# A change to a kernel

A Trainium2 kernel in Tile for eight cores. Each change is traced through the code before it is run; then its result is given, and at the end why.

## The inputs

From the reference program:

~~~python
D_MODEL = 1024
BATCH = 1
SEQ = 1024
DEPTH = 1
HEAD_DIM = 64
NSA_HEADS = 8
NSA_KV_HEADS = 2
SWA_HEADS = 8
SWA_KV_HEADS = 2
CMP_BLOCK = 32
CMP_STRIDE = 16
CMP_HIDDEN = 256
SLC_BLOCK = 64
N_SELECT = 16
NSA_WINDOW = 512
SWA_WINDOW = 128
Q_BLOCK = 128
RMS_EPS = 1e-6
NEG = -1e30
BIG = 1e30
NSA_WIDTH = NSA_HEADS * HEAD_DIM
SWA_WIDTH = SWA_HEADS * HEAD_DIM
KV_NSA = NSA_KV_HEADS * HEAD_DIM
KV_SWA = SWA_KV_HEADS * HEAD_DIM
SPLIT_SIZES = (NSA_WIDTH, 2 * KV_NSA, 2 * KV_NSA, 2 * KV_NSA, 3 * NSA_HEADS, NSA_WIDTH,
               SWA_WIDTH, 2 * KV_SWA, SWA_WIDTH, 2 * D_MODEL)
D_IN = sum(SPLIT_SIZES)
kernel_name = 'hybrid_nsa_swa_sink_gated_block'
_drawn_inputs = setup_float32
def setup_float32(seed: int = 0) -> dict:
    key = jax.random.key(0)
    ks = jax.random.split(key, 20)
    D, L, dh = D_MODEL, DEPTH, HEAD_DIM
    nrm = lambda k, shape, fan: jax.random.normal(k, shape, jnp.float32) * (fan ** -0.5)
    return {
        'x': jax.random.normal(ks[0], (BATCH, SEQ, D), jnp.float32),
        'c': jax.random.normal(ks[1], (BATCH, D), jnp.float32),
        'w_ada': nrm(ks[2], (L, D, 3 * D), D) * 0.5,
        'b_ada': 0.01 * jax.random.normal(ks[3], (L, 3 * D), jnp.float32),
        'g_pre': 1.0 + 0.05 * jax.random.normal(ks[4], (L, D), jnp.float32),
        'g_post': 1.0 + 0.05 * jax.random.normal(ks[5], (L, D), jnp.float32),
        'w_in': nrm(ks[6], (L, D, D_IN), D),
        'pe_cmp_k': 0.02 * jax.random.normal(ks[7], (L, CMP_BLOCK, dh), jnp.float32),
        'pe_cmp_v': 0.02 * jax.random.normal(ks[8], (L, CMP_BLOCK, dh), jnp.float32),
        'w_cmp_k1': nrm(ks[9], (L, CMP_BLOCK * dh, CMP_HIDDEN), CMP_BLOCK * dh),
        'w_cmp_k2': nrm(ks[10], (L, CMP_HIDDEN, dh), CMP_HIDDEN),
        'w_cmp_v1': nrm(ks[11], (L, CMP_BLOCK * dh, CMP_HIDDEN), CMP_BLOCK * dh),
        'w_cmp_v2': nrm(ks[12], (L, CMP_HIDDEN, dh), CMP_HIDDEN),
        'w_o_nsa': nrm(ks[13], (L, NSA_WIDTH, D), NSA_WIDTH),
        'w_o_swa': nrm(ks[14], (L, SWA_WIDTH, D), SWA_WIDTH),
        'w_out': nrm(ks[15], (L, D, D), D),
        'sinks': jax.random.normal(ks[16], (L, SWA_HEADS), jnp.float32),
    }
def setup_float32(seed=0):
    import zlib
    import numpy as np
    out = dict(_drawn_inputs(seed))
    spreads = {}
    factors = {'b_ada': 4.259, 'pe_cmp_k': 64.0, 'pe_cmp_v': 8.0}
    for name, (base, spread) in spreads.items():
        noise = np.random.default_rng([zlib.crc32(name.encode()), seed]).standard_normal(out[name].shape)
        drawn = base * np.exp(spread * noise) if base else spread * noise
        out[name] = __import__('jax').numpy.asarray(drawn.astype(out[name].dtype))
    for name, factor in factors.items():
        out[name] = (out[name] * factor).astype(out[name].dtype)
    return out
def setup_inputs():
    return {k: jnp.asarray(v).astype(jnp.bfloat16) for k, v in setup_float32(0).items()}
~~~

## The kernel

This version passes the check below. Parts that the changes do not touch are left out, as marked.

~~~python
import functools
import ml_dtypes
import numpy as np
import concourse.bass as bass
from concourse import mybir
from concourse.kernels.custom_comms.operand import DstId
from concourse.libnrt import get_dma_mask_from_physical, logical_to_physical_core_id
BF = mybir.dt.bfloat16
F32 = mybir.dt.float32
ACT = mybir.ActivationFunctionType
ALU = mybir.AluOpType
AX = mybir.AxisListType
N = 8
S = 1024
D = 1024
P = 128
DH = 64
NCB = 63
NEG = -1e30
EPS = 1e-6
KA = 100
SINK = 64
# ... lines 23 to 29 left out
def _const_tables():
    i = np.arange(P)
    ident = np.eye(P)
# ... lines 33 to 40 left out
    c1 = np.concatenate([ident, 32.0 * ident, ones, diag_s, far_s, cm_s], 1)
# ... lines 42 to 55 left out
        for kind, row in ((1, 0), (2, 1), (3, 3)):
# ... lines 57 to 75 left out
def _masks(me, cores, per):
    order = sorted(range(len(cores)), key=lambda t: bin(get_dma_mask_from_physical(me, cores[t])).count("1"))
    taken, out = 0, [0] * len(cores)
    for t in order:
        free = get_dma_mask_from_physical(me, cores[t]) & ~taken
        mine = [e for e in range(16) if free >> e & 1][:per]
        assert len(mine) == per
        out[t] = sum(1 << e for e in mine)
        taken |= out[t]
    return out
def kernel(tc, ins, outs):
# ... lines 87 to 90 left out
    c1_d = nc.inline_tensor(c1_np, name="tab_c1")
    cmt_d = nc.inline_tensor(cmt_np, name="tab_cmt")
    aug_d = nc.inline_tensor(_aug_tables(), name="tab_aug")
# ... lines 94 to 96 left out
    ) as psA, tc.psum_pool(name="pso", bufs=2) as psO:
        def T(name, shape, dt=BF):
            return sb.tile(shape, dt, name=name)
        def bank():
            return psA.tile([P, 512], F32, name="bank", tag="bank")
        def tileO():
            return psO.tile([P, 512], F32, name="op", tag="op")
        xn_mine = T("xn_mine", [P, 4, 8, P])
        xn_all = T("xn_all", [P, 8, 8, P])
        mod_mine = T("mod_mine", [P, 2], F32)
        mod_all = T("mod_all", [P, 8, 2], F32)
        gate_mine = T("gate_mine", [P, 1], F32)
        gate_all = T("gate_all", [P, 8, 1], F32)
# ... lines 110 to 130 stand in the diff
                    dma_engine_mask=mask,
                    pieces=[
                        ([src], [bass.Dst(dst, rid=to.rid, pnc=to.pnc, write_sem=sem.sem)]) for src, dst in pieces
                    ],
                )
            def exchange(build, local=None):
                for arm in tc.SwitchCoreId([ET.Pool], n=512):
                    r, cores, me = _chip(arm)
                    tr = build(arm, r, cores, me)
                    if tr:
                        cc.remote_dma_fused(tr, local_sem=local)
            x_h = T("x_h", [P, 4, D])
            xv = ins["x"][0].rearrange("(t p) d -> p t d", p=P)
            cT = T("cT", [P, 8])
            bT = T("bT", [P, 3])
            gpre = T("gpre", [P, 8])
            epsd = T("epsd", [P, 2], F32)
            nc.vector.memset(epsd[:, 0:1], EPS * D)
            nc.vector.memset(epsd[:, 1:2], EPS)
            warm = T("warm", [P, 1], F32)
            c1 = T("c1", list(c1_np.shape))
            w_ada = T("w_ada", [P, 8, 384])
            wav = ins["w_ada"][0].rearrange("(k p) c -> p k c", p=P)
# ... lines 154 to 157 left out
            nc.sync.dma_start(out=x_h[:, 1:2, :], in_=xv[:, 1:2, :])
            nc.sync.dma_start(out=x_h[:, 2:4, :], in_=xv[:, 2:4, :])
            pid = nc.sync.partition_id()
            nc.sync.dma_start(out=w_ada[:, :, 0:256], in_=wav[:, :, bass.ds(pid * 256, 256)])
            nc.sync.dma_start(out=bT[:, 0:2], in_=ins["b_ada"][0, bass.ds(pid * 256, 256)].rearrange("(j p) -> p j", p=P))
            ident = c1[:, 0:128]
            ident32 = c1[:, 128:256]
            ones = c1[:, 256:384]
# ... lines 166 to 173 stand in the diff
            br = pid % 4
            gr = pid // 4
            kcol = 512 + br * 256 + (br // 3) * 1048 + gr * 64
            wload(0, 64, kcol)
            wload(64, 64, kcol + 128)
# ... lines 179 to 188 stand in the diff
            nc.gpsimd.memset(vc[0:NCB, 64:65], 1.0)
# ... lines 190 to 196 stand in the diff
                if i % 2 == 0:
                    junk = wk.tile([P, D], BF, name="junk", bufs=1)
                    nc.scalar.activation(out=junk[:], in_=xt, func=ACT.Square, accum_out=ss[:])
                else:
                    junk2 = wk.tile([P, D], BF, name="junk2", bufs=1)
                    nc.vector.scalar_tensor_tensor(
                        out=junk2[:], in0=xt, scalar=1.0, in1=xt, op0=ALU.mult, op1=ALU.mult, accum_out=ss[:]
                    )
# ... lines 205 to 209 left out
                for h in range(2):
# ... lines 211 to 214 left out
                    dst = xn_mine[:, i, 4 * h : 4 * h + 4, :].rearrange("p k r -> p (k r)")
                    if h:
                        nc.scalar.copy(out=dst, in_=tp[:])
                    else:
                        nc.vector.tensor_copy(out=dst, in_=tp[:])
                def send_xn(arm, r, cores, me):
                    pair = [cores[r], cores[r ^ 1]]
                    m = _masks(me, pair, 8)
                    src = xn_mine[:, i].rearrange("p k s -> p (k s)")
                    dst = xn_all[:, (r % 2) * 4 + i].rearrange("p k s -> p (k s)")
                    return [transfer(arm, pair[t], m[t], e0, [(src, dst)]) for t in range(2)]
                exchange(send_xn, loc)
# ... lines 227 to 233 stand in the diff
            mps = bank()
            for j in range(2):
                for k in range(8):
                    nc.tensor.matmul(
                        mps[:, j : j + 1], lhsT=w_ada[:, k, j * P : (j + 1) * P], rhs=cT[:, k : k + 1], start=k == 0, stop=k == 7
                    )
            nc.vector.tensor_tensor(out=mod_mine[:], in0=mps[:, 0:2], in1=bT[:, 0:2], op=ALU.add)
            def send_mod(arm, r, cores, me):
                m = _masks(me, cores, 2)
                return [transfer(arm, cores[t], m[t], e1, [(mod_mine[:], mod_all[:, r, :])]) for t in range(N)]
            exchange(send_mod, loc)
            norm(2)
            norm(3)
# ... lines 247 to 256 stand in the diff
            w1 = T("w1", [P, 32, 64])
            for kv, name in enumerate(("w_cmp_k1", "w_cmp_v1")):
# ... lines 259 to 269 stand in the diff
                nc.vector.tensor_scalar(
                    out=ws[:, k, 0:128], in0=w_sb[:, k, 0:128], scalar1=amul[:, k : k + 1], scalar2=None, op0=ALU.mult
                )
            pid_v = nc.vector.partition_id()
            bps = tileO()
            bc = T("bc", [P, 8], F32)
            def bias(j):
                for k in range(8):
                    nc.tensor.matmul(
# ... lines 279 to 289 stand in the diff
                for k in range(8):
                    if k == 4 and between:
                        between()
                    nc.tensor.matmul(
                        ps[:], lhsT=ws[:, k, j * P : (j + 1) * P], rhs=xn_all[:, 4 * h : 4 * h + 4, k, :], start=k == 0, stop=k == 7
                    )
                return ps
            kvT = T("kvT", [P, S])
            def values_of(h):
                vps = psO.tile([P, 4, 64], BF, name="vps", tag="op")
                for t in range(4):
                    nc.tensor.transpose(vps[:, t, :], kvT[64:128, (4 * h + t) * P : (4 * h + t + 1) * P], c1[64:128, 64:128])
                nc.vector.tensor_copy(out=vsend[:, 4 * h : 4 * h + 4, 0:64], in_=vps[:])
                def send_kv(arm, r, cores, me):
                    mates = cores[r - r % 4 : r - r % 4 + 4]
                    m = _masks(me, mates, 4)
                    b = r % 4
                    hs = slice(h * 512, (h + 1) * 512)
                    if b == 0:
                        pieces = [(kvT[:, hs], kraw[:, hs])]
                    else:
                        n = "swb"[b - 1]
                        vs = slice(4 * h, 4 * h + 4)
                        pieces = [
                            (kvT[0:64, hs], ka[n][0:64, hs]),
                            (vsend[:, vs].rearrange("p t c -> p (t c)"), va[n][:, vs].rearrange("p t c -> p (t c)")),
                        ]
# ... lines 317 to 364 stand in the diff
                nc.scalar.activation(out=qb[0:64, hs], in_=ps[64:128, :], func=ACT.Identity, scale=0.125, bias=bc[64:128, 3:4])
            zs = T("zs", [P, S])
            def z_half(h):
                ps = proj(2, h)
                thz = wk.tile([P, 512], BF, name="thz", bufs=1)
                zl = wk.tile([P, 512], BF, name="zl", bufs=1)
                nc.scalar.activation(out=thz[:], in_=ps[:], func=ACT.Tanh, scale=0.5, bias=bc[:, 4:5])
                nc.scalar.activation(out=zl[:], in_=ps[:], func=ACT.Identity, bias=bc[:, 2:3])
                nc.vector.scalar_tensor_tensor(
# ... lines 374 to 386 stand in the diff
                segs = []
                for u, (b, j, m, part) in enumerate(unit):
                    if segs and segs[-1][0] == b:
                        segs[-1][2] += 1
                        segs[-1][4].append(m)
                    else:
                        segs.append([b, u, 1, j, [m], part])
                for b, u0, n, j0, ms, _ in segs:
                    kt, _, qt = wb[b]
                    masked = [(u, m) for u, m in enumerate(ms) if m]
                    nc.tensor.matmul(
                        ps[:, u0 * P : (u0 + n) * P], lhsT=qt[0:KA, qs], rhs=kt[0:KA, j0 * P : (j0 + n) * P], start=True, stop=not masked
                    )
                    for x, (u, m) in enumerate(masked):
                        nc.tensor.matmul(
                            ps[:, (u0 + u) * P : (u0 + u + 1) * P],
                            lhsT=ident,
                            rhs=diag_s if m == "diag" else far_s,
                            start=False,
# ... lines 406 to 428 stand in the diff
                        blk += [None] * (4 - len(blk) % 4)
# ... lines 430 to 442 stand in the diff
            def scores(unit):
                ps = bank()
                for u, (i, b, j, m, _, _) in enumerate(unit):
                    qs = slice(i * P, (i + 1) * P)
                    c = slice(u * P, (u + 1) * P)
                    if b == "c":
                        nc.tensor.matmul(ps[:, c], lhsT=ident, rhs=cmt[:, qs], start=True, stop=False)
                        nc.tensor.matmul(ps[:, c], lhsT=kc[0:KA, :], rhs=qa[0:KA, qs], start=False, stop=True)
                    else:
                        kt, _, qt = wb[b]
# ... lines 453 to 469 left out
            def values(unit, pt):
                for u, (i, b, j, m, first, last) in enumerate(unit):
# ... lines 472 to 475 left out
                    if b == "c":
                        nc.tensor.matmul(op[:, 65:130], lhsT=lhsT, rhs=vc[:, 65:130], start=False, stop=True)
                        nc.tensor.matmul(op[:, 0:65], lhsT=lhsT, rhs=vc[:, 0:65], start=True, stop=True)
                        finish_a(i)
                    else:
                        o0 = {"b": 65, "w": 130, "s": 195}[b]
                        nc.tensor.matmul(
                            op[:, o0 : o0 + 65], lhsT=lhsT, rhs=wb[b][1][:, j, :], start=first, stop=last and b != "b"
                        )
# ... lines 485 to 501 stand in the diff
                on = ons.pop(i)
                tp = ops.pop(i)[:, 260:388]
                nc.tensor.matmul(tp[64:128, :], lhsT=on[:, 1, :], rhs=ident, start=True, stop=True)
                for n, b in enumerate((0, 2, 3)):
                    nc.tensor.matmul(tp[0:64, :], lhsT=on[:, b, :], rhs=ident, start=n == 0, stop=n == 2)
                nc.vector.tensor_tensor(out=ogT[:, qs], in0=tp, in1=zs[:, qs], op=ALU.mult)
            def merge(g):
                ps = bank()
# ... lines 510 to 520 left out
            def gate_row():
                cc.wait_inc(eg, 16, acquire=[gate_all[:]])
                gp = T("gp", [P, 8])
                nc.vector.tensor_tensor(out=gp[:], in0=gate_all[:].rearrange("p r j -> p (r j)"), in1=gpost[:], op=ALU.mult)
                for h in range(2):
                    ps = bank()
                    for k in range(4):
                        nc.tensor.matmul(
                            ps[:, k * P : (k + 1) * P], lhsT=gp[:, 4 * h + k : 4 * h + k + 1].to_broadcast([P, P]), rhs=ident, start=True, stop=True
                        )
                    nc.scalar.copy(out=grow[:, h * 512 : (h + 1) * 512], in_=ps[:])
# ... lines 532 to 537 stand in the diff
                for k in range(8):
                    nc.tensor.matmul(mps[:, 0:1], lhsT=w_ada[:, k, 256:384], rhs=cT[:, k : k + 1], start=k == 0, stop=k == 7)
                nc.vector.tensor_tensor(out=gate_mine[:], in0=mps[:, 0:1], in1=bT[:, 2:3], op=ALU.add)
                def send_gate(arm, r, cores, me):
# ... lines 542 to 562 stand in the diff
            hth = T("hth", [P, 64], F32)
            hsb = T("hsb", [P, 64], F32)
            nc.scalar.activation(out=hth[:, 0:NCB], in_=hps[:, 0:NCB], func=ACT.Tanh, scale=0.5, bias=hb[:, 1:2])
            nc.vector.tensor_scalar(out=hsb[:, 0:NCB], in0=hps[:, 0:NCB], scalar1=hb[:, 0:1], scalar2=None, op0=ALU.add)
            nc.vector.scalar_tensor_tensor(
                out=hid_mine[:, 0:NCB], in0=hth[:, 0:NCB], scalar=1.0, in1=hsb[:, 0:NCB], op0=ALU.add, op1=ALU.mult
            )
            def send_hid(arm, r, cores, me):
                mates = cores[r - r % 4 : r - r % 4 + 4]
                m = _masks(me, mates, 4)
                b = r % 4
                pieces = [
                    (hid_mine[64 * v : 64 * v + 64], hid[64 * (b % 2) : 64 * (b % 2) + 64, b // 2, 64 * v : 64 * v + 64])
                    for v in range(2)
# ... lines 577 to 586 stand in the diff
            woa = T("woa", [P, 4, D])
# ... lines 588 to 593 stand in the diff
            nc.sync.dma_start(out=wob[:], in_=ins["w_o_swa"][0].rearrange("(k p) d -> p k d", p=P))
            nc.sync.dma_start(out=wout[:], in_=ins["w_out"][0].rearrange("(k p) d -> p k d", p=P))
            def finish_cmp():
                cc.wait_inc(e5, 16, acquire=[hid[:]])
                kcp = bank()
                for c in range(2):
                    nc.tensor.matmul(kcp[0:64, 0:NCB], lhsT=w2[:, 0, c, :], rhs=hid[:, c, 0:NCB], start=c == 0, stop=c == 1)
# ... lines 601 to 607 stand in the diff
                    nc.tensor.matmul(
# ... lines 609 to 663 stand in the diff
            due = {}
            step = 0
# ... lines 666 to 672 stand in the diff
                    for x in unit:
# ... lines 674 to 690 stand in the diff
                        row_max_unit(i + AHEAD, u)
                    ahead = ahead[take:]
# ... lines 693 to 698 stand in the diff
                        merge(i - 6)
            drain(1)
            step += 1
            for x in list(due):
                if x < 7:
                    del due[x]
                    finish_b(x)
# ... lines 706 to 708 left out
            def send_o(arm, r, cores, me):
                m = _masks(me, cores, 2)
                pr = slice(64 * (r % 2), 64 * (r % 2) + 64)
# ... lines 712 to 723 left out
            cc.wait_inc(e3, 16, acquire=[rec_a[:], rec_b[:]])
# ... lines 725 to 781 left out
            for arm in tc.SwitchCoreId([ET.Pool, ET.SP], n=512):
                r, cores, me = _chip(arm)
                if r == 0:
# ... lines 785 to 787 left out
                    for n in range(4):
                        sl = slice(n * 256, (n + 1) * 256)
                        cc.wait_inc(e4[n], 56, acquire=[rec_o[:, :, sl]])
# ... lines 791 to 793 left out
~~~

## The check

Each version is built for the chip and then run in the instruction-level simulator with its race detector on. The run must end, and the outputs must be finite and agree with the reference within bounds. A version can fail by a data race, a semaphore race, a deadlock, NaN or inf, wrong values, a read of memory that it has not written, or a refusal by the build. The simulator fills memory that was never written with NaN and refuses most reads of bytes that still belong to an earlier tile. Tile gives a tile its slot at its first write; tiles of one tag take their slots in the order in which the code first writes them, while other ready work may be reordered; a deadlock over slots is found when the kernel is built.

## Change 1, to the kernel above

~~~diff
--- before.py
+++ after.py
@@ -110,21 +110,24 @@
         kraw = T("kraw", [P, S])
         ka = {b: T("ka_" + b, [P, S]) for b in ("s", "w", "b")}
         va = {b: T("va_" + b, [P, 8, 65]) for b in ("s", "w", "b")}
+        gi_mine = T("gi_mine", [P, 8, 4], F32)
+        gi = T("gi", [P, 8, 4], F32)
         hid_mine = T("hid_mine", [P, 64])
         hid = T("hid", [P, 2, 128])
         rec_a = T("rec_a", [P, 4, P])
         rec_b = T("rec_b", [P, 4, P])
         rec_o = T("rec_o", [P, 8, D])
-        shared = [xn_all[:], mod_all[:], gate_all[:], kraw[:], hid[:], rec_a[:], rec_b[:], rec_o[:]]
+        shared = [xn_all[:], mod_all[:], gate_all[:], gi[:], kraw[:], hid[:], rec_a[:], rec_b[:], rec_o[:]]
         shared += [ka[b][0:64, :] for b in ka] + [va[b][:] for b in va]
         def block_of(r):
             return (r % 2) * 4 + r // 2
-        with tc.collective(replica_groups=[list(range(N))], shared_outs=shared, sems=11) as cc, tc.manual_schedule(
+        with tc.collective(replica_groups=[list(range(N))], shared_outs=shared, sems=12) as cc, tc.manual_schedule(
             engines={ET.SP, ET.PE}
         ):
             e0, e1, eg, e2, e5, e3 = cc.sems[:6]
             e4 = cc.sems[6:10]
             loc = cc.sems[10]
+            eb = cc.sems[11]
             def transfer(arm, phys, mask, sem, pieces):
                 to = DstId(rid=arm.pa.rid, pnc=phys % N)
                 return bass.RemoteDMATransfer(
@@ -166,8 +169,8 @@
             diag_s = c1[:, 384:512]
             far_s = c1[:, 512:640]
             cm_s = c1[:, 640 : 640 + 8 * NCB]
-            w_sb = T("w_sb", [P, 8, 387])
-            ws = T("ws", [P, 8, 387])
+            w_sb = T("w_sb", [P, 8, 384])
+            ws = T("ws", [P, 8, 384])
             wv = w_in[0].rearrange("(k p) c -> p k c", p=P)
             def wload(c0, n, col):
                 nc.sync.dma_start(out=w_sb[:, :, c0 : c0 + n], in_=wv[:, :, bass.ds(col, n)])
@@ -179,10 +182,9 @@
             nc.sync.dma_start(out=gpre[:], in_=ins["g_pre"][0].rearrange("(k p) -> p k", p=P))
             vsend = T("vsend", [P, 8, 65])
             vc = T("vc", [P, 130])
-            cmx = T("cmx", [P, 8], F32)
             negw = T("negw", [P, 8, 68])
             kc = T("kc", [P, P])
-            gt = T("gt", [P, 8, 4], F32)
+            pm = T("pm", [P, 8, 4, 4], F32)
             nc.gpsimd.memset(vsend[:], 1.0)
             nc.gpsimd.memset(negw[:], 0.0)
             nc.gpsimd.memset(vc[:], 0.0)
@@ -190,7 +192,9 @@
             nc.gpsimd.memset(vc[SINK : SINK + 1, 129:130], 1.0)
             nc.gpsimd.memset(kc[0:64, :], 0.0)
             nc.gpsimd.memset(hid_mine[:], 0.0)
-            nc.gpsimd.memset(gt[:], 0.5)
+            nc.gpsimd.memset(gi_mine[:], 2.0)
+            nc.gpsimd.memset(pm[:], 1e29)
+            nc.gpsimd.memset(pm[:, :, 2, 0], 0.0)
             def norm(i):
                 xt = x_h[:, i, :]
                 ss = wk.tile([P, 1], F32, name="ss", bufs=4)
@@ -227,7 +231,7 @@
             wm0 = T("wm0", [P, 512])
             nc.vector.memset(wm0[:], 0.0)
             idle = bank()
-            for _ in range(12):
+            for _ in range(10):
                 nc.tensor.matmul(idle[:], lhsT=wm0[:, 0:P], rhs=wm0[:], start=True, stop=True)
             norm(0)
             norm(1)
@@ -247,10 +251,13 @@
             idle = bank()
             for _ in range(5):
                 nc.tensor.matmul(idle[:], lhsT=ident, rhs=x_h[:, 0, 0:512], start=True, stop=True)
+            nc.scalar.activation(out=warm[:], in_=xn_mine[:, 3, 7, 0:1], func=ACT.Tanh)
             nc.vector.tensor_copy(out=w_sb[:, 0, 128:130], in_=xn_mine[:, 3, 3, 126:128])
             nc.scalar.copy(out=w_sb[:, 0, 130:132], in_=xn_mine[:, 3, 7, 126:128])
             wload(128, 64, pid * 64)
             wload(192, 64, pid * 64 + 1816)
+            wg = T("wg", [P, 8, 24])
+            nc.sync.dma_start(out=wg[:], in_=wv[:, :, 1280:1304])
             pe = T("pe", [32, 128])
             nc.sync.dma_start(out=pe[:, 0:64], in_=ins["pe_cmp_k"][0])
             nc.sync.dma_start(out=pe[:, 64:128], in_=ins["pe_cmp_v"][0])
@@ -259,11 +266,21 @@
                 nc.sync.dma_start(
                     out=w1[64 * kv : 64 * kv + 64], in_=ins[name][0].rearrange("(t d) c -> d t c", t=32)
                 )
-            wg = T("wg", [P, 8, 24])
             cc.wait_inc(e1, 16, acquire=[mod_all[:]])
             mod = mod_all[:].rearrange("p r j -> p (r j)")
             amul = T("amul", [P, 8], F32)
             nc.vector.scalar_tensor_tensor(out=amul[:], in0=mod[:, 8:16], scalar=1.0, in1=gpre[:], op0=ALU.add, op1=ALU.mult)
+            hT = T("hT", [P, 8, P])
+            pid_p = nc.gpsimd.partition_id()
+            for k in range(8):
+                nc.gpsimd.tensor_scalar(
+                    out=hT[:, k, :],
+                    in0=xn_mine[:, bass.ds(pid_p // 2, 1), k, :].rearrange("p o r -> p (o r)"),
+                    scalar1=amul[:, k : k + 1],
+                    scalar2=mod[:, k : k + 1],
+                    op0=ALU.mult,
+                    op1=ALU.add,
+                )
             shf = T("shf", [P, 8])
             nc.vector.tensor_copy(out=shf[:], in_=mod[:, 0:8])
             for k in range(8):
@@ -279,11 +296,12 @@
                         bps[:, j : j + 1], lhsT=w_sb[:, k, j * P : (j + 1) * P], rhs=shf[:, k : k + 1], start=k == 0, stop=k == 7
                     )
             bias(0)
+            idle = bank()
+            for _ in range(5):
+                nc.tensor.matmul(idle[:], lhsT=ident, rhs=x_h[:, 0, 0:512], start=True, stop=True)
             nc.vector.tensor_copy(out=bc[:, 0:1], in_=bps[:, 0:1])
             for k in range(8):
-                nc.vector.tensor_scalar(
-                    out=ws[:, k, 128:256], in0=w_sb[:, k, 128:256], scalar1=amul[:, k : k + 1], scalar2=None, op0=ALU.mult
-                )
+                nc.scalar.mul(out=ws[:, k, 128:256], in_=w_sb[:, k, 128:256], mul=amul[:, k : k + 1])
             cc.wait_inc(e0, 64, acquire=[xn_all[:]])
             def proj(j, h, between=None):
                 ps = bank()
@@ -317,48 +335,38 @@
                     return [transfer(arm, mates[t], m[t], e2, pieces) for t in range(4)]
                 exchange(send_kv, loc)
             def kv_out(h, ps):
-                m = h * 512 + 256
-                nc.vector.tensor_scalar(out=kvT[:, m - 256 : m], in0=ps[:, 0:256], scalar1=bc[:, 0:1], scalar2=None, op0=ALU.add)
-                nc.scalar.activation(out=kvT[:, m : m + 256], in_=ps[:, 256:512], func=ACT.Identity, bias=bc[:, 0:1])
+                m = h * 512 + (256 if h else 512)
+                nc.vector.tensor_scalar(
+                    out=kvT[:, h * 512 : m], in0=ps[:, 0 : m - h * 512], scalar1=bc[:, 0:1], scalar2=None, op0=ALU.add
+                )
+                if h:
+                    nc.scalar.activation(out=kvT[:, m : m + 256], in_=ps[:, 256:512], func=ACT.Identity, bias=bc[:, 0:1])
             kv_out(0, proj(0, 0))
             kv_out(1, proj(0, 1, lambda: values_of(0)))
             bias(1)
-            values_of(1)
             nc.vector.tensor_scalar(out=bc[:, 3:4], in0=bps[:, 1:2], scalar1=0.125, scalar2=None, op0=ALU.mult)
-            gpost = T("gpost", [P, 8])
+            peT = T("peT", [P, 32])
+            hps = bank()
+            hb = T("hb", [P, 2], F32)
+            def hidden(col, n, rhs):
+                for t in range(32):
+                    for kv in range(2):
+                        pr = slice(64 * kv, 64 * kv + 64)
+                        nc.tensor.matmul(hps[pr, col : col + n], lhsT=w1[pr, t, :], rhs=rhs(pr, t), start=t == 0, stop=t == 31)
+            def positions():
+                pps = psO.tile([P, 32], BF, name="pps", tag="op")
+                nc.tensor.transpose(pps[:], pe[:], c1[0:32, 0:32])
+                nc.vector.tensor_copy(out=peT[:], in_=pps[:])
+                hidden(64, 1, lambda pr, t: peT[pr, t : t + 1])
+                nc.vector.tensor_copy(out=hb[:, 0:1], in_=hps[:, 64:65])
+                nc.vector.tensor_scalar(out=hb[:, 1:2], in0=hps[:, 64:65], scalar1=0.5, scalar2=None, op0=ALU.mult)
             q2 = T("q2", [P, 2, S])
             qa, qb = q2[:, 0, :], q2[:, 1, :]
-            def aug(dst, kind, n):
-                nc.sync.dma_start(out=dst, in_=aug_d[bass.ds(pid, 1), kind, :, :n].rearrange("o r c -> (o r) c"))
-            nc.vector.tensor_copy(out=qa[64:KA, 0:2], in_=vsend[64:KA, 7, 62:64])
-            nc.vector.tensor_copy(out=w_sb[:, 0, 256:258], in_=vsend[:, 7, 62:64])
-            nc.vector.tensor_copy(out=w_sb[:, 0, 320:322], in_=vsend[:, 7, 62:64])
-            nc.vector.tensor_copy(out=wg[:, 0, 0:2], in_=vsend[:, 7, 62:64])
-            nc.vector.tensor_copy(out=w_ada[:, 0, 256:258], in_=vsend[:, 7, 62:64])
-            aug(qa[64:KA], 0, S)
-            aug(qb[64:KA], 0, S)
-            aug(ka["s"][64:KA], 1, S)
-            aug(ka["w"][64:KA], 2, S)
-            aug(ka["b"][64:KA], 3, S)
-            nc.sync.dma_start(out=c1[:, 384:], in_=c1_d[:, 384:])
-            nc.sync.dma_start(out=w_ada[:, :, 256:384], in_=wav[:, :, bass.ds(pid * 128 + 2048, 128)])
-            nc.sync.dma_start(out=bT[:, 2:3], in_=ins["b_ada"][0, bass.ds(pid * 128 + 2048, 128)].rearrange("(j p) -> p j", p=P))
-            nc.sync.dma_start(out=wg[:], in_=wv[:, :, 1280:1304])
-            wload(256, 64, pid * 64 + 1304)
-            wload(320, 64, pid * 64 + 2584)
-            aug(kc[64:KA], 4, P)
-            nc.sync.dma_start(out=kc[96:97, SINK : SINK + 1], in_=ins["sinks"][0:1, bass.ds(pid, 1)])
-            sink = T("sink", [P, 1])
-            nc.sync.dma_start(out=sink[:], in_=ins["sinks"][0:1, bass.ds(pid, 1)].broadcast_to([P, 1]))
-            w2 = T("w2", [P, 2, 2, 64])
-            nc.sync.dma_start(out=w2[:, 0], in_=ins["w_cmp_k2"][0].rearrange("(c p) d -> p c d", p=P))
-            nc.sync.dma_start(out=w2[:, 1], in_=ins["w_cmp_v2"][0].rearrange("(c p) d -> p c d", p=P))
-            cmt = T("cmt", [P, S])
-            nc.sync.dma_start(out=cmt[:], in_=cmt_d[:, :])
-            nc.sync.dma_start(out=gpost[:], in_=ins["g_post"][0].rearrange("(k p) -> p k", p=P))
             for h in range(2):
                 hs = slice(h * 512, (h + 1) * 512)
-                ps = proj(1, h)
+                ps = proj(1, h, None if h else lambda: values_of(1))
+                if h == 0:
+                    positions()
                 nc.vector.tensor_scalar(
                     out=qa[0:64, hs], in0=ps[0:64, :], scalar1=0.125, scalar2=bc[0:64, 3:4], op0=ALU.mult, op1=ALU.add
                 )
@@ -374,13 +382,10 @@
                     out=zs[:, h * 512 : (h + 1) * 512], in0=thz[:], scalar=1.0, in1=zl[:], op0=ALU.add, op1=ALU.mult
                 )
             wb = {"s": (ka["s"], va["s"], qa), "w": (ka["w"], va["w"], qa), "b": (ka["b"], va["b"], qb)}
-            nsink = T("nsink", [P, 1], F32)
-            nc.vector.tensor_scalar(out=nsink[:], in0=sink[:], scalar1=-1.0, scalar2=None, op0=ALU.mult)
             def blocks(b, i):
                 lo = {"s": 0, "w": max(0, i - 4), "b": max(0, i - 1)}[b]
                 far = {"s": -1, "w": i - 4, "b": i - 1}[b]
                 return [(j, "diag" if j == i else "far" if j == far else "") for j in range(lo, i + 1)]
-            MAXCOL = {"s": 64, "w": 65, "b": 67}
             def row_max_unit(i, unit):
                 qs = slice(i * P, (i + 1) * P)
                 ps = bank()
@@ -406,23 +411,11 @@
                             stop=x == len(masked) - 1,
                         )
                 for b, u0, n, _, _, part in segs:
-                    src = ps[:, u0 * P : (u0 + n) * P]
-                    fin_col = negw[:, i, MAXCOL[b] : MAXCOL[b] + 1]
-                    if part == "only" and b != "b":
-                        nc.vector.tensor_reduce(out=fin_col, in_=src, axis=AX.X, op=ALU.max, negate=True)
-                        continue
-                    if part in ("only", "first"):
-                        mx = maxima[i, b] = wk.tile([P, 1], F32, name="mx" + b, bufs=3)
-                    else:
-                        mx = wk.tile([P, 1], F32, name="my" + b, bufs=3)
-                    nc.vector.tensor_reduce(out=mx[:], in_=src, axis=AX.X, op=ALU.max, negate=True)
-                    if part == "only":
-                        nc.vector.tensor_scalar(out=fin_col, in0=mx[:], scalar1=nsink[:], scalar2=None, op0=ALU.min)
-                    elif part == "last":
-                        nc.vector.tensor_scalar(out=fin_col, in0=mx[:], scalar1=maxima[i, b][:], scalar2=None, op0=ALU.min)
-            maxima = {}
+                    nc.vector.tensor_reduce(
+                        out=pm[:, i, "swcb".index(b), part : part + 1], in_=ps[:, u0 * P : (u0 + n) * P], axis=AX.X, op=ALU.max, negate=True
+                    )
             def row_max_units(i):
-                blk = [("b", j, m, "only") for j, m in blocks("b", i)]
+                blk = [("b", j, m, 0) for j, m in blocks("b", i)]
                 for b in "ws":
                     bl = blocks(b, i)
                     if b == "s" and len(blk) % 4 and len(bl) > 4 - len(blk) % 4 and len(bl) <= 4:
@@ -430,13 +423,13 @@
                     base = len(blk)
                     parts = [(base + u) // 4 for u in range(len(bl))]
                     for u, (j, m) in enumerate(bl):
-                        part = "only" if parts[0] == parts[-1] else "first" if parts[u] == parts[0] else "last" if parts[u] == parts[-1] else "mid"
-                        blk.append((b, j, m, part))
+                        blk.append((b, j, m, parts[u] - parts[0]))
                 res = []
                 for u in range(0, len(blk), 4):
                     res.append([x for x in blk[u : u + 4] if x])
                 return res
             def put_max(i):
+                nc.vector.tensor_reduce(out=negw[:, i, 64:68], in_=pm[:, i], axis=AX.X, op=ALU.min)
                 ps = bank()
                 nc.tensor.matmul(ps[0:68, 0:128], lhsT=negw[:, i, :], rhs=ident, start=True, stop=True)
                 nc.scalar.copy(out=q2[64:68, :, i * P : (i + 1) * P], in_=ps[64:68, 0:128].unsqueeze(1).to_broadcast([4, 2, P]))
@@ -485,17 +478,15 @@
             def finish_a(i):
                 o4 = ops[i][:, 0:260].rearrange("p (b c) -> p b c", c=65)
                 sm = wk.tile([P, 4], F32, name="sm")
-                nc.vector.tensor_scalar(out=sm[:], in0=o4[:, :, 64], scalar1=1e-30, scalar2=None, op0=ALU.max)
+                nc.vector.scalar_tensor_tensor(
+                    out=sm[:], in0=o4[:, :, 64], scalar=1e-30, in1=gi[:, i, :], op0=ALU.max, op1=ALU.mult
+                )
                 rc = wk.tile([P, 4], F32, name="rc")
                 nc.vector.reciprocal(out=rc[:], in_=sm[:])
-                fa = wk.tile([P, 4], F32, name="fa")
-                nc.vector.tensor_tensor(out=fa[:], in0=rc[:], in1=gt[:, i, :], op=ALU.mult)
                 on = ons[i] = wk.tile([P, 4, 64], BF, name="on")
-                for b in range(4):
-                    if b % 2:
-                        nc.scalar.mul(out=on[:, b, :], in_=o4[:, b, 0:64], mul=fa[:, b : b + 1])
-                    else:
-                        nc.vector.tensor_scalar(out=on[:, b, :], in0=o4[:, b, 0:64], scalar1=fa[:, b : b + 1], scalar2=None, op0=ALU.mult)
+                nc.vector.tensor_tensor(
+                    out=on[:], in0=o4[:, :, 0:64], in1=rc[:].unsqueeze(2).to_broadcast([P, 4, 64]), op=ALU.mult
+                )
             ogT = T("ogT", [P, S])
             def finish_b(i):
                 qs = slice(i * P, (i + 1) * P)
@@ -532,6 +523,46 @@
             def row_max(i):
                 for u in row_max_units(i):
                     row_max_unit(i, u)
+            gpost = T("gpost", [P, 8])
+            def aug(dst, kind, n):
+                nc.sync.dma_start(out=dst, in_=aug_d[bass.ds(pid, 1), kind, :, :n].rearrange("o r c -> (o r) c"))
+            nc.vector.tensor_copy(out=qa[64:KA, 0:2], in_=vsend[64:KA, 7, 62:64])
+            nc.vector.tensor_copy(out=w_sb[:, 0, 256:258], in_=vsend[:, 7, 62:64])
+            nc.vector.tensor_copy(out=w_sb[:, 0, 320:322], in_=vsend[:, 7, 62:64])
+            nc.vector.tensor_copy(out=w_ada[:, 0, 256:258], in_=vsend[:, 7, 62:64])
+            aug(qa[64:KA], 0, S)
+            aug(qb[64:KA], 0, S)
+            aug(ka["s"][64:KA], 1, S)
+            aug(ka["w"][64:KA], 2, S)
+            aug(ka["b"][64:KA], 3, S)
+            nc.sync.dma_start(out=c1[:, 384:], in_=c1_d[:, 384:])
+            nc.sync.dma_start(out=w_ada[:, :, 256:384], in_=wav[:, :, bass.ds(pid * 128 + 2048, 128)])
+            nc.sync.dma_start(out=bT[:, 2:3], in_=ins["b_ada"][0, bass.ds(pid * 128 + 2048, 128)].rearrange("(j p) -> p j", p=P))
+            wload(256, 64, pid * 64 + 1304)
+            wload(320, 64, pid * 64 + 2584)
+            aug(kc[64:KA], 4, P)
+            nc.sync.dma_start(out=kc[96:97, SINK : SINK + 1], in_=ins["sinks"][0:1, bass.ds(pid, 1)])
+            sink = T("sink", [P, 1])
+            nc.sync.dma_start(out=sink[:], in_=ins["sinks"][0:1, bass.ds(pid, 1)].broadcast_to([P, 1]))
+            w2 = T("w2", [P, 2, 2, 64])
+            nc.sync.dma_start(out=w2[:, 0], in_=ins["w_cmp_k2"][0].rearrange("(c p) d -> p c d", p=P))
+            nc.sync.dma_start(out=w2[:, 1], in_=ins["w_cmp_v2"][0].rearrange("(c p) d -> p c d", p=P))
+            cmt = T("cmt", [P, S])
+            nc.sync.dma_start(out=cmt[:], in_=cmt_d[:, :])
+            nc.sync.dma_start(out=gpost[:], in_=ins["g_post"][0].rearrange("(k p) -> p k", p=P))
+            gps = bank()
+            for k in range(8):
+                nc.tensor.matmul(gps[:, 0:24], lhsT=hT[:, k, :], rhs=wg[:, k, :], start=k == 0, stop=k == 7)
+            gx = T("gx", [P, 24], F32)
+            nc.scalar.activation(out=gx[:], in_=gps[:, 0:24], func=ACT.Tanh, scale=0.5)
+            nc.vector.tensor_scalar(out=gx[:], in0=gx[:], scalar1=0.25, scalar2=0.25, op0=ALU.mult, op1=ALU.add)
+            nc.vector.tensor_scalar(out=gx[:], in0=gx[:], scalar1=1e-30, scalar2=None, op0=ALU.max)
+            for c, j in ((0, 0), (2, 2), (3, 1)):
+                nc.vector.reciprocal(out=gi_mine[:, :, c], in_=gx[:, 8 * j : 8 * j + 8])
+            def send_branch(arm, r, cores, me):
+                m = _masks(me, cores, 2)
+                return [transfer(arm, cores[t], m[t], eb, [(gi_mine[:, t, :], gi[:, block_of(r), :])]) for t in range(N)]
+            exchange(send_branch, loc)
             grow = T("grow", [P, D])
             def gate_send():
                 mps = bank()
@@ -542,21 +573,9 @@
                     m = _masks(me, cores, 2)
                     return [transfer(arm, cores[t], m[t], eg, [(gate_mine[:], gate_all[:, r, :])]) for t in range(N)]
                 exchange(send_gate, loc)
-            pps = psO.tile([P, 32], BF, name="pps", tag="op")
-            nc.tensor.transpose(pps[:], pe[:], c1[0:32, 0:32])
-            peT = T("peT", [P, 32])
-            nc.vector.tensor_copy(out=peT[:], in_=pps[:])
-            hps = bank()
-            hb = T("hb", [P, 2], F32)
-            def hidden(col, n, rhs):
-                for t in range(32):
-                    for kv in range(2):
-                        pr = slice(64 * kv, 64 * kv + 64)
-                        nc.tensor.matmul(hps[pr, col : col + n], lhsT=w1[pr, t, :], rhs=rhs(pr, t), start=t == 0, stop=t == 31)
-            hidden(64, 1, lambda pr, t: peT[pr, t : t + 1])
-            nc.vector.tensor_copy(out=hb[:, 0:1], in_=hps[:, 64:65])
-            nc.vector.tensor_scalar(out=hb[:, 1:2], in0=hps[:, 64:65], scalar1=0.5, scalar2=None, op0=ALU.mult)
-            gate_send()
+            nsink = T("nsink", [P, 1], F32)
+            nc.vector.tensor_scalar(out=nsink[:], in0=sink[:], scalar1=-1.0, scalar2=None, op0=ALU.mult)
+            nc.vector.tensor_scalar(out=pm[:, :, 3, 3], in0=pm[:, :, 3, 3], scalar1=nsink[:], scalar2=None, op0=ALU.min)
             cc.wait_inc(e2, 32, acquire=[kraw[:]] + [ka[b][0:64, :] for b in ka] + [va[b][:] for b in va])
             kr = kraw[:].rearrange("p (b t) -> p b t", t=16)
             hidden(0, NCB, lambda pr, t: kr[pr, t // 16 : t // 16 + NCB, t % 16])
@@ -577,10 +596,11 @@
                 ]
                 return [transfer(arm, mates[t], m[t], e5, pieces) for t in range(4)]
             exchange(send_hid, loc)
+            gate_send()
             cc.wait_inc(
                 loc,
-                16 * 9,
-                acquire_for_writing=[xn_mine[:], mod_mine[:], kvT[:], vsend[:], gate_mine[:], hid_mine[:]],
+                16 * 10,
+                acquire_for_writing=[xn_mine[:], mod_mine[:], kvT[:], vsend[:], gate_mine[:], hid_mine[:], gi_mine[:]],
                 block_collective=True,
             )
             wm = T("wm", [P, 8, 2 * D])
@@ -588,6 +608,7 @@
             wob = T("wob", [P, 4, D])
             wout = T("wout", [P, 8, D])
             nc.vector.tensor_copy(out=wm[:, 0, 0:2], in_=hid_mine[:, 60:62])
+            nc.vector.tensor_copy(out=wm[:, 0, 2:3], in_=gate_mine[:])
             for h in range(2):
                 nc.sync.dma_start(out=wm[:, :, h * D : (h + 1) * D], in_=wv[:, :, 3096 + h * D : 3096 + (h + 1) * D])
             nc.sync.dma_start(out=woa[:], in_=ins["w_o_nsa"][0].rearrange("(k p) d -> p k d", p=P))
@@ -601,7 +622,8 @@
                 for c in range(2):
                     nc.tensor.matmul(kcp[0:NCB, 64:128], lhsT=hid[:, c, 64 : 64 + NCB], rhs=w2[:, 1, c, :], start=c == 0, stop=c == 1)
                 nc.vector.tensor_scalar(out=kc[0:64, :NCB], in0=kcp[0:64, 0:NCB], scalar1=0.5, scalar2=None, op0=ALU.mult)
-                nc.vector.tensor_scalar(out=vc[0:NCB, 0:64], in0=kcp[0:NCB, 64:128], scalar1=0.5, scalar2=None, op0=ALU.mult)
+                nc.scalar.mul(out=vc[0:NCB, 0:64], in_=kcp[0:NCB, 64:128], mul=0.5)
+            def max_cmp():
                 cps = bank()
                 nc.tensor.matmul(cps[:, 0 : 8 * NCB], lhsT=ident, rhs=cm_s, start=True, stop=False)
                 for t in range(8):
@@ -609,55 +631,17 @@
                         cps[:, t * NCB : (t + 1) * NCB], lhsT=qa[0:KA, t * P : (t + 1) * P], rhs=kc[0:KA, 0:NCB], start=False, stop=t == 7
                     )
                 nc.vector.tensor_reduce(
-                    out=cmx[:], in_=cps[:, 0 : 8 * NCB].rearrange("p (t c) -> p t c", t=8), axis=AX.X, op=ALU.max, negate=True
-                )
-                nc.vector.tensor_scalar(out=negw[:, :, 66], in0=cmx[:], scalar1=1e29, scalar2=None, op0=ALU.min)
+                    out=pm[:, :, 2, 0], in_=cps[:, 0 : 8 * NCB].rearrange("p (t c) -> p t c", t=8), axis=AX.X, op=ALU.max, negate=True
+                )
             row_max(0)
             bias(2)
             nc.vector.tensor_copy(out=bc[:, 2:3], in_=bps[:, 2:3])
             nc.vector.tensor_scalar(out=bc[:, 4:5], in0=bps[:, 2:3], scalar1=0.5, scalar2=None, op0=ALU.mult)
-            nc.vector.tensor_copy(
-                out=w_sb[:, :, 384:387],
-                in_=wg[:].rearrange("p k (j h) -> p k j h", h=8)[:, :, :, bass.ds(pid_v, 1)].rearrange("p k j o -> p k (j o)"),
-            )
             for k in range(8):
-                nc.scalar.mul(out=ws[:, k, 256:387], in_=w_sb[:, k, 256:387], mul=amul[:, k : k + 1])
-            gps = bank()
-            for t in range(8):
-                for k in range(8):
-                    nc.tensor.matmul(
-                        gps[:, t * 3 : t * 3 + 3], lhsT=xn_all[:, t, k, :], rhs=ws[:, k, 384:387], start=k == 0, stop=k == 7
-                    )
-            for k in range(8):
-                nc.tensor.matmul(
-                    gps[:, 24:27], lhsT=shf[:, k : k + 1].to_broadcast([P, P]), rhs=w_sb[:, k, 384:387], start=k == 0, stop=k == 7
-                )
-            gb = T("gb", [P, 3], F32)
-            nc.vector.tensor_copy(out=gb[:], in_=gps[:, 24:27])
-            gx = T("gx", [P, 8, 3], F32)
-            nc.vector.tensor_tensor(
-                out=gx[:], in0=gps[:, 0:24].rearrange("p (t j) -> p t j", j=3), in1=gb[:].unsqueeze(1).to_broadcast([P, 8, 3]), op=ALU.add
-            )
-            nc.scalar.activation(out=gx[:], in_=gx[:], func=ACT.Tanh, scale=0.5)
-            nc.vector.tensor_scalar(out=gt[:, :, 0:1], in0=gx[:, :, 0:1], scalar1=0.25, scalar2=0.25, op0=ALU.mult, op1=ALU.add)
-            nc.vector.tensor_scalar(out=gt[:, :, 2:3], in0=gx[:, :, 2:3], scalar1=0.25, scalar2=0.25, op0=ALU.mult, op1=ALU.add)
-            nc.vector.tensor_scalar(out=gt[:, :, 3:4], in0=gx[:, :, 1:2], scalar1=0.25, scalar2=0.25, op0=ALU.mult, op1=ALU.add)
+                nc.scalar.mul(out=ws[:, k, 256:384], in_=w_sb[:, k, 256:384], mul=amul[:, k : k + 1])
             z_half(0)
+            put_max(0)
             row_max(1)
-            finish_cmp()
-            z_half(1)
-            put_max(0)
-            hT = T("hT", [P, 8, P])
-            pid_p = nc.gpsimd.partition_id()
-            for k in range(8):
-                nc.gpsimd.tensor_scalar(
-                    out=hT[:, k, :],
-                    in0=xn_mine[:, bass.ds(pid_p // 2, 1), k, :].rearrange("p o r -> p (o r)"),
-                    scalar1=amul[:, k : k + 1],
-                    scalar2=mod[:, k : k + 1],
-                    op0=ALU.mult,
-                    op1=ALU.add,
-                )
             AHEAD = 2
             LAG = 2
             pending = []
@@ -666,7 +650,7 @@
             def drain(keep):
                 while len(pending) > keep:
                     unit, pt = pending.pop(0)
-                    for x in [x for x in due if due[x] <= step]:
+                    for x in [x for x in due if due[x] <= step or any(x == y[0] - 2 for y in unit)]:
                         del due[x]
                         finish_b(x)
                     values(unit, pt)
@@ -674,17 +658,20 @@
                         if x[1] == "c":
                             due[x[0]] = step + 2
             for i in range(8):
-                blk = [(i - 1, "c", 0, "", True, True)] if i else []
+                blk = [(i - 1, "c", 0, "", True, True)] if i > 1 else []
                 for b in "wsb":
                     bl = blocks(b, i)
                     blk += [(i, b, j, m, u == 0, u == len(bl) - 1) for u, (j, m) in enumerate(bl)]
-                if i == 7:
-                    blk.append((7, "c", 0, "", True, True))
+                if i in (1, 7):
+                    blk.append((7 if i == 7 else 0, "c", 0, "", True, True))
                 units = [blk[u : u + 4] for u in range(0, len(blk), 4)]
                 ahead = row_max_units(i + AHEAD) if i + AHEAD < 8 else []
                 for n, unit in enumerate(units):
                     pt = scores(unit)
-                    if n == 0 and i + 1 < 8:
+                    if i == 1 and n == 0:
+                        put_max(0)
+                        put_max(1)
+                    if n == 0 and 1 < i + 1 < 8:
                         put_max(i + 1)
                     take = len(ahead) if n == len(units) - 1 else -(-len(ahead) // (len(units) - n))
                     for u in ahead[:take]:
@@ -693,6 +680,12 @@
                     drain(LAG - 1)
                     pending.append((unit, pt))
                     step += 1
+                    if i == 0:
+                        put_max(1)
+                        finish_cmp()
+                        z_half(1)
+                        max_cmp()
+                        cc.wait_inc(eb, 16, acquire=[gi[:]])
                     if i == 5 and n == 0:
                         gate_row()
                     if i >= 6 and n == 1:
~~~

### Trace

1. Inventory, in diff order.
- New shared `gi`, local `gi_mine`; `sems` 11 to 12; `eb = cc.sems[11]`.
- `w_sb`, `ws` 387 to 384 columns.
- `cmx`, `gt` go; `pm` [P,8,4,4] F32 comes with two memsets.
- Idle matmuls 12 to 10; a Tanh warm-up; `wg` loaded early.
- `hT` moved up, after the `e1` wait; more idle matmuls; `ws` 128:256 scaled on ScalarE.
- `kv_out` split changed; `values_of(1)` placed inside `proj(1, 0)`; `hps`/`pps` work moved into `positions()`.
- Late loads moved down; branch gates computed for own tokens, sent on `eb`.
- `row_max_unit` writes `pm`; `put_max` reduces it; `finish_a` uses `gi`.
- `gate_send` later; `loc` wait 16*9 to 16*10.
- `finish_cmp` split into `max_cmp`; block 0's "c" unit, `put_max` calls and the `drain` condition change.

2. Semaphores. `e4 = cc.sems[6:10]`, `loc` is 10, `eb` is 11, so 12 fit. `send_branch` uses `_masks(me, cores, 2)`: each receiver gets 8 senders times 2 engines = 16, matching `cc.wait_inc(eb, 16, ...)`. On `loc`: four xn, mod, two kv, branch, hid and gate make 10 exchanges of 16 each, 160. `gate_send()` still precedes that wait. Counts agree.

3. Is all of `gi` written, with the right rows? `block_of(r)` gives 0,4,1,5,2,6,3,7 for r = 0..7, a bijection. `xn_mine[pid // 2]` on core r is token block (r%2)*4 + r//2, the same number. `gx[:, 8*j : 8*j+8]` holds eight heads; `gi_mine[:, t, :]` goes to core t, whose head was formerly chosen by `pid_v`. Columns (0,0), (2,2), (3,1) repeat the old `gt` mapping; column 1 stays 2.0 = 1/0.5. The first read is in `finish_a`, run after the `eb` wait as step 8 shows.

4. Gate arithmetic. 0.25*tanh + 0.25, floored at 1e-30, then the reciprocal; `sm = max(o,1e-30)*gi`; its reciprocal is gt/o as before. With o = 0 and gi = 2 the reciprocal is 5e29, finite, times a zero numerator. Even gi = 1e30 times sums of some hundreds fits fp32. The shift formerly in `gps[:, 24:27]` is now inside `hT` through `scalar2=mod[:, k : k + 1]`. The new VectorE operations each have one PSUM tensor (`o4`) and one SBUF tensor (`gi` or `rc`), which the Trainium skill's PSUM page allows: at most one tensor input from PSUM.

5. `pm` slots. Parts for i = 7: b has 2 blocks at base 0, part 0; w has 5 at base 2, (2..6)//4 = 0,1; s has 8 at base 7, 7..14, parts 1,2,3, less 1 gives 0..2. All are below 4. For i = 2, b 2 and w 3 give base 5 for s, with 3 blocks at 5..7, one part; the padding test needs len(bl) > 3, so it does not fire. The sink sits at `pm[:, :, 3, 3]`, never written by b. Unused parts hold 1e29, also the old cap for "c": min(1e30, 1e29) = 1e29. `"swcb"` gives columns 64..67, equal to `MAXCOL` and 66 for "c".

6. `max_cmp` now runs after `put_max(0)` and `put_max(1)`, so `qa[64:68]` of blocks 0 and 1 is no longer the table's. Does `cps` then contain a subtracted maximum? `pm[:, :, 2, 0]` was memset to 0.0 after the 1e29 memset, so the early `put_max` writes min(0, 1e29) = 0 in row 66. Rows 64, 65, 67 hold the s, w, b maxima; the table for `kc` is not printed, but the before version's "c" scores multiply the same `kc[0:KA]` by a `qa` already holding those rows, and passes, so they likely do not enter the columns 0:NCB that `max_cmp` reads. Blocks 2..7 get `put_max` only after `max_cmp`. The compressed maxima come out clean.

7. Are the true "c" values in place before "c" scores? i = 0 has w,s,b, one unit, then `put_max(1)`, `finish_cmp`, `z_half(1)`, `max_cmp`. i = 1: [w,w,s,s], [b,b,c0]. After unit 0's scores, `put_max(0)`, `put_max(1)`, `put_max(2)` run; c0 is scored in unit 1. The s/w/b rows of block 1 are rewritten with the same values, so units 0 and 1 share one shift. `row_max_units(2)` ran in i = 0 before `put_max(2)`. For i = 2..6, `put_max(i+1)` follows row maxima taken at i-1. Every block is covered.

8. The psO slots (two) with c0 delayed. Step 2 pops u0, writing ops[0]; step 3 pops i = 1 unit 0, ops[1]; step 4 pops [b,b,c0], `finish_a(0)`, due[0] = 6. Step 5 pops [c1,w2,w2,w2], which opens ops[2]. Under the old test 6 <= 5 fails and both slots would be held. The new test `x == y[0] - 2` gives 0 == 2-2, so `finish_b(0)` runs first and frees the slot. Then due[1] = 7; step 7 finishes block 1, and step 8 pops the unit that opens ops[3]. Middle trips repeat this. `gi` is first read at step 4, after the wait at the end of i = 0.

9. Accumulation bits in ops[0]: w, s, b each begin with start on their own block; b is last, so its bits are set when `op[:, 65:130]` adds with start=False; the `op[:, 0:65]` start comes after. ops[1] is another bank, so values of block 1 between do not clear it.

10. Earlier psO users: `bps` holds one slot until `bc[:, 4:5]`; vps(0), vps(1), pps take the other in turn, each emptied by a VectorE copy. `vps` is written at k == 4 of `proj(1, 0)`, after `kv_out(1, ...)` wrote its source. `bps` ends before `z_half(0)`, before ops[0].

11. `hps` is a long-lived "bank" from `positions()` to the `hsb` read; between come only `proj(1, 1)` and `gps`, since `gate_send` moved behind. The depth of psA is not printed; formerly `gate_send`'s bank was the one opened inside that life. `hidden` interleaves two halves in different quadrants, legal by the Trainium skill's PSUM page, which calls groups in different quadrants of one bank independent.

12. Moved reads. `wg` and `hT` are written before `gps`; `pe`, `w1` before `positions`; `qa[64:KA]`, `diag_s`, `cm_s`, `w2`, `sink` are loaded before `row_max(0)`. `kv_out(0)` covers 0:512; `kv_out(1)` covers 512:768 and 768:1024. `ws` ends at 384, the last column `proj(2)` reads. The removed `wg` marker guarded only load timing. The `wm[:, 0, 2:3]` copy is overwritten by the later load, ordered by Tile. `gi_mine` is not written after its send.

13. Weighing. No fault was found. The riskiest new access is `max_cmp` reading `qa` rows already changed by `put_max`; `nc.gpsimd.memset(pm[:, :, 2, 0], 0.0)` closes it. The slot order is closed by the new `drain` condition. The residual risk lies in unseen psA and wk depths. The forecast is that the version passes.

Verdict before the run: it passes the check (chance of passing: 85 in 100).

### Result

The version passed the check.

## Why change 1 passed

A near version deadlocked:

~~~text
concourse.bass_interp.DeadlockException: Deadlock detected!
Tile op_5996 (needed by I-5997, InstMatmult from kernel.py::455) is waiting for a slot of tag 'op' (without tag= or offset=, a tile's tag is its name) of pool 'pso' (bufs=2); all of that tag's slots are held by op_5924, op_5949.
If the tiles on a line above must be live at the same time, raise bufs= for their tag or give some of them another tag.
Core 0, ins I-5998, InstMatmult from kernel.py::455 deadlocked waiting for instruction I-5997, InstMatmult from kernel.py::455 to start in instruction I-5998
[cut]
~~~

From that version to this one (the hunks that bear on the fault; 13 others are left out):

~~~diff
--- before.py
+++ after.py
@@ -644,5 +651,5 @@
                 while len(pending) > keep:
                     unit, pt = pending.pop(0)
-                    for x in [x for x in due if due[x] <= step]:
+                    for x in [x for x in due if due[x] <= step or any(x == y[0] - 2 for y in unit)]:
                         del due[x]
                         finish_b(x)
~~~

The place most easily broken is the two-slot tag `op`. Block 0's "c" unit now closes block 1, so by the trace's count (LAG 2, one pop per trip) it is popped at step 4. That sets `due[0]` to 6. Step 5 pops block 2's first unit, [c1, w2, w2, w2], whose w matmul needs a third tile. The old test `due[x] <= step` asks 6 <= 5 and leaves block 0 open, while `finish_b(0)`, which ends its tile, stands later on the same PE queue under `manual_schedule`. PE then waits for a slot that only its own later work frees.

The near version has that old test. Its message fits: `op_5996` waits in tag 'op' with bufs=2, both slots held by `op_5924` and `op_5949`. These are likely the tiles of blocks 2, 0 and 1; the message names no block. The added `or any(x == y[0] - 2 for y in unit)` is true for x = 0 and block 2, so `finish_b(0)` is issued before `values`.

In the kernel before change 1, c0 led block 1's two units, so the two-step delay expired just at block 2's first unit. The rule is in the code and the message: two slots, both held, and the third tile must follow the release of one of them.

On a chip. No chip run of this version is shown, and a pass in the simulator leaves that open.

The trace in hindsight. The forecast was right. Step 8 decided it: it counted pops 2 to 5, saw that "6 <= 5 fails and both slots would be held", and closed it with the added condition, which is what the near run confirms. The `loc` count of 10 exchanges, 160, recounts, as do the parts for i = 7 and i = 2. Step 11 left the depth of psA open and step 6 leaned on an unprinted `kc` table; the pass settles both for the simulator. Step 12's word that the removed `wg` marker guarded only load timing is a guess.

To carry over. When a unit that starts a fixed delay before a tile's release is moved later in a software pipeline, recount at which step a tile of that tag is first written while all the tag's slots are held, and, under `manual_schedule`, check that the release of one of them is issued before it on the same queue.
